# A change to a kernel

A Trainium2 kernel in Tile for eight cores. Each change is traced through the code before it is run; then its result is given, and at the end why.

## The inputs

From the reference program:

~~~python
D_MODEL = 1024
BATCH = 1
SEQ = 1024
DEPTH = 2
N_MIXERS = 2
RMS_EPS = 1e-6
SB_HEADS = 8
SB_HEAD_DIM = D_MODEL // SB_HEADS
SB_WIDTH = SB_HEADS * SB_HEAD_DIM
Q_BLOCK = 128
HG_HEAD_K = 128
HG_HEADS = D_MODEL // HG_HEAD_K
HG_HEAD_V = D_MODEL // HG_HEADS
HG_KEY_WIDTH = HG_HEADS * HG_HEAD_K
HG_VALUE_WIDTH = HG_HEADS * HG_HEAD_V
CHUNK = 64
kernel_name = "hybrid_stickbreaking_hgrn2_trunk"
_drawn_inputs = setup_float32
def setup_float32(seed: int = 0) -> dict:
    key = jax.random.key(0)
    ks = jax.random.split(key, 12)
    n_a = (DEPTH + 1) // 2
    n_b = DEPTH // 2
    def normal(k, shape, scale):
        return jax.random.normal(k, shape, jnp.float32) * scale
    return {
        "x": normal(ks[0], (BATCH, SEQ, D_MODEL), 1.0),
        "sb_norm": 1.0 + normal(ks[1], (n_a, D_MODEL), 0.02),
        "sb_w_in": normal(ks[2], (n_a, D_MODEL, 4 * SB_WIDTH), D_MODEL ** -0.5),
        "sb_q_gain": 1.0 + normal(ks[3], (n_a, SB_HEAD_DIM), 0.02),
        "sb_k_gain": 1.0 + normal(ks[4], (n_a, SB_HEAD_DIM), 0.02),
        "sb_w_out": normal(ks[5], (n_a, SB_WIDTH, D_MODEL), SB_WIDTH ** -0.5),
        "hg_norm": 1.0 + normal(ks[6], (n_b, D_MODEL), 0.02),
        "hg_w_in": normal(ks[7], (n_b, D_MODEL, 2 * HG_KEY_WIDTH + 2 * HG_VALUE_WIDTH), D_MODEL ** -0.5),
        "hg_o_gain": 1.0 + normal(ks[8], (n_b, HG_HEAD_V), 0.02),
        "hg_w_out": normal(ks[9], (n_b, HG_VALUE_WIDTH, D_MODEL), HG_VALUE_WIDTH ** -0.5),
        "hg_lb_logits": normal(ks[10], (DEPTH, HG_KEY_WIDTH), 0.1),
    }
def setup_float32(seed=0):
    import zlib
    import numpy as np
    out = dict(_drawn_inputs(seed))
    spreads = {}
    factors = {'sb_norm': 4.118,
     'sb_q_gain': 8.0,
     'sb_k_gain': 8.0,
     'hg_norm': 3.879,
     'hg_o_gain': 5.51,
     'hg_lb_logits': 8.0}
    for name, (base, spread) in spreads.items():
        noise = np.random.default_rng([zlib.crc32(name.encode()), seed]).standard_normal(out[name].shape)
        drawn = base * np.exp(spread * noise) if base else spread * noise
        out[name] = __import__('jax').numpy.asarray(drawn.astype(out[name].dtype))
    for name, factor in factors.items():
        out[name] = (out[name] * factor).astype(out[name].dtype)
    return out
def setup_inputs():
    return {k: jnp.asarray(v).astype(jnp.bfloat16) for k, v in setup_float32(0).items()}
~~~

## The kernel

This version passes the check below.

~~~python
import contextlib
import numpy as np
import ml_dtypes
import concourse.bass as bass
from concourse import mybir
BF = mybir.dt.bfloat16
F32 = mybir.dt.float32
F16 = mybir.dt.float16
U16 = mybir.dt.uint16
ALU = mybir.AluOpType
AF = mybir.ActivationFunctionType
NPBF = ml_dtypes.bfloat16
EPS = 1e-6
SEQ = 1024
LEVELS = (1, 2, 4, 8, 16, 32, 64)
PIECES = ((0, 2), (2, 2), (4, 2), (6, 1), (7, 1))
def input_shard_spec():
    eight = ("core_a", "core_b", "hbm")
    return {
        "sb_w_out": (None, None, eight),
        "hg_w_out": (None, None, eight),
        "hg_lb_logits": (None, eight),
    }
def level_masks():
    m = np.zeros((128, len(LEVELS), 64), np.float32)
    s = np.arange(128)
    for li, b in enumerate(LEVELS):
        odd = np.concatenate([np.arange(o, o + b) for o in range(b, 128, 2 * b)])
        m[:, li, :] = (s[:, None] // b + 1 == odd[None, :] // b) & ((s[:, None] // b) % 2 == 0)
    return m.reshape(128, -1)
def interleave(*streams):
    left = [[s, n, 0] for s, n in streams]
    while left:
        left.sort(key=lambda e: (e[2] + 0.5) / e[1])
        e = left[0]
        e[2] += 1
        try:
            next(e[0])
        except StopIteration:
            left.remove(e)
def kernel(tc, ins, outs):
    nc = tc.nc
    out = outs[0]
    pe, act, dve, pool, sp = nc.tensor, nc.scalar, nc.vector, nc.gpsimd, nc.sync
    with contextlib.ExitStack() as st:
        cst = st.enter_context(tc.sbuf_pool(name="cst", bufs=1))
        big = st.enter_context(tc.sbuf_pool(name="big", bufs=1))
        wk = st.enter_context(tc.sbuf_pool(name="wk", bufs=2))
        pZ = st.enter_context(tc.psum_pool(name="pZ", bufs=1))
        pT = st.enter_context(tc.psum_pool(name="pT", bufs=1))
        pO = st.enter_context(tc.psum_pool(name="pO", bufs=1))
        pX = st.enter_context(tc.psum_pool(name="pX", bufs=3))
        pY = st.enter_context(tc.psum_pool(name="pY", bufs=2))
        def const(name, arr, eng, dt):
            t = cst.tile(list(arr.shape), dt, name=name)
            eng.dma_start(out=t[:], in_=nc.inline_tensor(arr, name="tab_" + name)[:])
            return t
        pid = sp.partition_id()
        x = ins["x"][0]
        xt = [big.tile([128, 1024], BF, name="xt%d" % b, tag="xt%d" % (b % 6)) for b in range(8)]
        eye = np.eye(128, dtype=np.float32)
        IB = const("IB", eye.astype(NPBF), sp, BF)
        G = cst.tile([32, 128], BF, name="G")
        dve.memset(G[:], 0.0)
        act.dma_start(out=G[0:8, :], in_=ins["sb_norm"][0].rearrange("(k p) -> k p", p=128))
        act.dma_start(out=G[8:16, :], in_=ins["hg_norm"][0].rearrange("(k p) -> k p", p=128))
        act.dma_start(out=G[16:17, :], in_=ins["sb_q_gain"][:, :])
        act.dma_start(out=G[17:18, :], in_=ins["sb_k_gain"][:, :])
        act.dma_start(out=G[18:19, :], in_=ins["hg_o_gain"][:, :])
        act.dma_start(out=G[19:21, :], in_=ins["hg_lb_logits"][:, :])
        sp.dma_start(out=xt[0][:], in_=x[0:128, :])
        W1r = big.tile([128, 8, 4, 128], BF, name="W1r", tag="Wr")
        w1v = ins["sb_w_in"][0].rearrange("(k p) (j c) -> p k j c", p=128, j=4)
        for k in range(8):
            sp.dma_start(out=W1r[:, k], in_=w1v[:, k, :, bass.ds(pid * 128, 128)])
        for b in range(1, 8):
            sp.dma_start(out=xt[b][:], in_=x[b * 128:b * 128 + 128, :])
        neg = np.where(np.arange(128)[None, :] >= np.arange(128)[:, None], -1e30, 0.0)
        NEG = const("NEG", neg.astype(np.float32).astype(NPBF), sp, BF)
        xc = big.tile([128, 8, 128], BF, name="xc")
        sp.dma_start(out=xc[:], in_=x.rearrange("(b p) d -> p b d", p=128)[:, :, bass.ds(pid * 128, 128)])
        Wo1 = big.tile([128, 8, 128], BF, name="Wo1")
        sp.dma_start(out=Wo1[:], in_=ins["sb_w_out"][0].rearrange("(k p) c -> p k c", p=128))
        W2r = big.tile([128, 8, 4, 128], BF, name="W2r", tag="Wr")
        w2v = ins["hg_w_in"][0].rearrange("(k p) (j c) -> p k j c", p=128, j=4)
        for k in range(8):
            sp.dma_start(out=W2r[:, k], in_=w2v[:, k, :, bass.ds(pid * 128, 128)])
        LM = const("LM", level_masks().astype(NPBF), sp, BF)
        Wo2 = big.tile([128, 8, 128], BF, name="Wo2")
        sp.dma_start(out=Wo2[:], in_=ins["hg_w_out"][0].rearrange("(k p) c -> p k c", p=128))
        mh = cst.tile([128, 8], F32, name="mh")
        dve.memset(mh[:], -0.5)
        onesb = cst.tile([128, 1], BF, name="onesb")
        dve.memset(onesb[:], 1.0)
        ones32 = cst.tile([128, 128], F32, name="ones32")
        dve.memset(ones32[:], 1.0)
        oga = [big.tile([128, 8, n * 128], BF, name="oga%d" % p) for p, (_, n) in enumerate(PIECES)]
        u2a = [big.tile([128, 8, n * 130], U16, name="u2a%d" % p) for p, (_, n) in enumerate(PIECES)]
        o2a = [big.tile([128, 8, n * 128], BF, name="o2a%d" % p) for p, (_, n) in enumerate(PIECES)]
        oua = [big.tile([128, 8, n * 128], BF, name="oua%d" % p) for p, (_, n) in enumerate(PIECES)]
        msg = [big.tile([128, n * 130], U16, name="msg%d" % p) for p, (_, n) in enumerate(PIECES)]
        cc = st.enter_context(tc.collective(
            replica_groups=[list(range(8))], sems=4 * len(PIECES),
            shared_outs=[t[:] for t in oga + u2a + o2a + oua]))
        semq = list(cc.sems)
        def gather(dst, src):
            s = semq.pop(0)
            inc = cc.remote_dma_broadcast_einops(dst, src, remote_sem=s, repeat="R p f -> S p R f")
            cc.wait_inc(s, inc, acquire=[dst])
        def rstd(ss, n, cols, tag):
            m = wk.tile([128, cols], F32, name="rm" + tag)
            dve.tensor_scalar(m[:], ss, 1.0 / n, EPS, ALU.mult, ALU.add)
            r = wk.tile([128, cols], F32, name="rr" + tag)
            pool.tensor_tensor(r[:], m[:], mh[:, 0:cols], ALU.pow)
            return r
        I16 = cst.tile([128, 128], F16, name="I16")
        dve.tensor_copy(I16[:], IB[:])
        I32 = cst.tile([128, 128], F32, name="I32")
        act.copy(I32[:], IB[:])
        pgn = pT.tile([128, 32], BF, name="pgn", tag="T")
        pe.transpose(pgn[:], G[:], IB[0:32, 0:32])
        gf = cst.tile([128, 32], F32, name="gf")
        dve.tensor_copy(gf[:], pgn[:])
        ld = cst.tile([128, 2], F32, name="ld")
        dve.tensor_tensor(ld[:, 0:1], gf[:, 20:21], gf[:, 19:20], ALU.subtract)
        dve.tensor_tensor(ld[:, 1:2], gf[:, 19:20], gf[:, 20:21], ALU.subtract)
        lb = cst.tile([128, 2], F32, name="lb")
        act.activation(lb[:], ld[:], AF.Sigmoid)
        W1 = big.tile([128, 8, 512], F16, name="W1")
        W2 = big.tile([128, 8, 512], F16, name="W2")
        def scale_w(dst, src, g0):
            for k in range(8):
                dve.tensor_scalar(dst[:, k, :], src[:, k].rearrange("p j c -> p (j c)"),
                                  gf[:, g0 + k:g0 + k + 1], None, ALU.mult)
        xT = [big.tile([128, 8, 128], BF, name="xT%d" % b) for b in range(8)]
        rx = {}
        qT = big.tile([128, SEQ], F16, name="qT")
        kT = big.tile([128, SEQ], F16, name="kT")
        V = big.tile([128, 8, 128], BF, name="V")
        scale = 128.0 ** -0.5
        def prep(b):
            px = pX.tile([128, 8, 128], BF, name="px", tag="X")
            for k in range(8):
                pe.transpose(px[:, k, :], xt[b][:, k * 128:(k + 1) * 128], IB[:])
            dve.tensor_copy(xT[b][:, 0:4, :], px[:, 0:4, :])
            act.copy(xT[b][:, 4:8, :], px[:, 4:8, :])
            jx = wk.tile([128, 1024], BF, name="jx")
            ssx = wk.tile([128, 1], F32, name="ssx")
            act.activation(jx[:], xt[b][:], AF.Square, accum_out=ssx[:])
            m = wk.tile([128, 1], F32, name="rmx")
            dve.tensor_scalar(m[:], ssx[:], 1.0 / 1024, EPS, ALU.mult, ALU.add)
            rx[b] = big.tile([128, 1], F32, name="rx%d" % b)
            pool.tensor_tensor(rx[b][:], m[:], mh[:, 0:1], ALU.pow)
        silg = {}
        def proj1(b):
            pj = pX.tile([128, 512], F32, name="pj", tag="X")
            for k in range(8):
                pe.matmul(pj[:], lhsT=xT[b][:, k, :], rhs=W1[:, k, :], start=k == 0, stop=k == 7)
            yield
            r = rx[b]
            ssq = wk.tile([128, 2], F32, name="ssq")
            jk = wk.tile([128, 256], BF, name="jk")
            for i in range(2):
                act.activation(jk[:, i * 128:i * 128 + 128], pj[:, i * 128:i * 128 + 128], AF.Square,
                               scale=r[:], accum_out=ssq[:, i:i + 1])
            qk = wk.tile([128, 256], F16, name="qk")
            dve.tensor_scalar(qk[:], pj[:, 0:256], r[:], None, ALU.mult)
            sg = wk.tile([128, 128], F16, name="sg")
            act.activation(sg[:], pj[:, 384:512], AF.Sigmoid, scale=r[:])
            act.activation(V[:, b, :], pj[:, 256:384], AF.Copy, scale=r[:])
            rq = rstd(ssq[:], 128, 2, "q")
            yield
            silg[b] = big.tile([128, 128], F16, name="silg%d" % b)
            dve.scalar_tensor_tensor(silg[b][:], pj[:, 384:512], r[:], sg[:], ALU.mult, ALU.mult)
            dg = wk.tile([128, 2, 128], F16, name="dg")
            pt = pY.tile([128, 2, 128], F32, name="pt", tag="Y")
            for i in range(2):
                dve.tensor_scalar(dg[:, i, :], I16[:], rq[:, i:i + 1], None, ALU.mult)
                pe.matmul(pt[:, i, :], lhsT=qk[:, i * 128:i * 128 + 128], rhs=dg[:, i, :], start=True, stop=True)
            sl = slice(b * 128, b * 128 + 128)
            act.activation(qT[:, sl], pt[:, 0, :], AF.Copy, scale=gf[:, 16:17])
            dve.tensor_scalar(kT[:, sl], pt[:, 1, :], gf[:, 17:18], None, ALU.mult)
            yield
        def attend(b, og):
            L = (b + 1) * 128
            C = wk.tile([128, SEQ], F32, name="C")
            P = wk.tile([128, SEQ + 1], F32, name="P")
            w = wk.tile([128, SEQ], BF, name="w")
            wT = wk.tile([128, SEQ], BF, name="wT")
            dve.memset(P[:, L:L + 1], 1.0)
            parts = [(s, min(512, L - s)) for s in range(0, L, 512)][::-1]
            for s, n in parts:
                z = pZ.tile([128, 512], F32, name="z", tag="Z")
                last = s + n == L
                pe.matmul(z[:, 0:n], lhsT=qT[:, L - 128:L], rhs=kT[:, s:s + n], start=True, stop=not last)
                if last:
                    pe.matmul(z[:, n - 128:n], lhsT=IB[:], rhs=NEG[:], start=False, stop=True)
                act.activation(C[:, s:s + n], z[:, 0:n], AF.Sigmoid, scale=-scale)
                cr = C[:, s:s + n][:, ::-1]
                dve.tensor_tensor_scan(P[:, s:s + n][:, ::-1], cr, cr, 1.0 if last else P[:, s + n:s + n + 1],
                                       ALU.mult, ALU.bypass)
                pool.tensor_tensor(w[:, s:s + n], P[:, s + 1:s + n + 1], P[:, s:s + n], ALU.subtract)
                yield
            po = pO.tile([128, 128], F32, name="po", tag="O")
            first = True
            for s, n in parts:
                pw = pT.tile([128, 512], BF, name="pw", tag="T")
                for i in range(0, n, 128):
                    pe.transpose(pw[:, i:i + 128], w[:, s + i:s + i + 128], IB[:])
                act.copy(wT[:, s:s + n], pw[:, 0:n])
                for i in range(0, n, 128):
                    blk = (s + i) // 128
                    pe.matmul(po[:], lhsT=wT[:, s + i:s + i + 128], rhs=V[:, blk, :],
                              start=first, stop=(s == 0 and i == n - 128))
                    first = False
                yield
            ot = wk.tile([128, 128], BF, name="ot")
            dve.tensor_tensor(ot[:], po[:], silg[b][:], ALU.mult)
            pgt = pT.tile([128, 128], BF, name="pgt", tag="T")
            pe.transpose(pgt[:], ot[:], IB[:])
            act.copy(og, pgt[:])
            yield
        def attention(p):
            b0, nb = PIECES[p]
            og = big.tile([128, nb * 128], BF, name="og%d" % p)
            for b in range(b0, b0 + nb):
                yield from attend(b, og[:, (b - b0) * 128:(b - b0) * 128 + 128])
            gather(oga[p][:], og[:])
            yield
        S = [big.tile([128, 128], F32, name="S%d" % i) for i in range(2)]
        S16 = [big.tile([128, 128], F16, name="SH%d" % i) for i in range(2)]
        def layer2(p):
            b0, NB = PIECES[p]
            PT = NB * 128
            ph = pX.tile([128, PT], F32, name="ph", tag="X")
            for r in range(8):
                pe.matmul(ph[:], lhsT=Wo1[:, r, :], rhs=oga[p][:, r, :], start=r == 0, stop=False)
            for i in range(NB):
                pe.matmul(ph[:, i * 128:i * 128 + 128], lhsT=xc[:, b0 + i, :], rhs=IB[:],
                          start=False, stop=i == NB - 1)
            h = msg[p][:, 0:PT].bitcast(F16)
            sqh = wk.tile([128, PT], BF, name="sqh")
            act.activation(sqh[:], ph[:], AF.Square)
            dve.tensor_copy(h, ph[:])
            yield
            pss = pY.tile([128, NB], F32, name="pss", tag="Y")
            for i in range(NB):
                pe.matmul(pss[:, i:i + 1], lhsT=sqh[:, i * 128:i * 128 + 128], rhs=onesb[:], start=True, stop=True)
            act.copy(msg[p][:, PT:].bitcast(F32), pss[:])
            gather(u2a[p][:], msg[p][:])
            yield
            ua = u2a[p][:, :, 0:PT].bitcast(F16)
            sr = wk.tile([128, NB], F32, name="sr")
            dve.tensor_reduce(sr[:], u2a[p][:, :, PT:].bitcast(F32).rearrange("p r b -> p b r"),
                              mybir.AxisListType.X, ALU.add)
            rh = rstd(sr[:], 1024, NB, "h")
            pf = pX.tile([128, 2, PT], F32, name="pf", tag="X")
            pq = pX.tile([128, 2, PT], F32, name="pq", tag="X")
            def project(dst, j):
                for k in range(8):
                    pe.matmul(dst, lhsT=W2[:, k, j * 128:j * 128 + 128], rhs=ua[:, k, :],
                              start=k == 0, stop=k == 7)
            project(pf[:, 0, :], 1)
            rd = wk.tile([128, NB, 128], F32, name="rd")
            prb = pY.tile([128, PT], F32, name="prb", tag="Y")
            for i in range(NB):
                dve.tensor_scalar(rd[:, i, :], I32[:], rh[:, i:i + 1], None, ALU.mult)
            pe.matmul(prb[:], lhsT=ones32[:], rhs=rd[:].rearrange("p b t -> p (b t)"), start=True, stop=True)
            rb = wk.tile([128, PT], F32, name="rb")
            act.copy(rb[:], prb[:])
            yield
            tf = wk.tile([128, PT], F32, name="tf")
            dve.tensor_tensor(tf[:], pf[:, 0, :], rb[:], ALU.mult)
            sf = wk.tile([128, PT], F32, name="sf")
            act.activation(sf[:], tf[:], AF.Sigmoid)
            project(pq[:, 0, :], 0)
            project(pq[:, 1, :], 3)
            yield
            T = [wk.tile([128, PT >> l], F32, name="T%d" % l) for l in range(8)]
            dve.tensor_scalar(T[0][:], sf[:], lb[:, 1:2], lb[:, 0:1], ALU.mult, ALU.add)
            QK = wk.tile([128, 2, PT], F16, name="QK")
            dve.tensor_scalar(QK[:, 1, :], T[0][:], -1.0, 1.0, ALU.mult, ALU.add)
            for l in range(7):
                tv = T[l][:].rearrange("p (n c) -> p n c", c=2)
                pool.tensor_tensor(T[l + 1][:], tv[:, :, 0], tv[:, :, 1], ALU.mult)
            tq = wk.tile([128, 2, PT], F16, name="tq")
            dve.tensor_tensor(tq[:], pq[:], rb[:].unsqueeze(1).broadcast_to([128, 2, PT]), ALU.mult)
            sq2 = wk.tile([128, 2, PT], F16, name="sq2")
            act.activation(sq2[:], tq[:], AF.Sigmoid)
            qg = wk.tile([128, 2, PT], F16, name="qg")
            dve.tensor_tensor(qg[:], tq[:], sq2[:], ALU.mult)
            q0 = qg[:, 0, :]
            dve.tensor_tensor(QK[:, 0, :], q0, T[0][:], ALU.mult)
            yield
            for i in range(NB):
                for k in range(8):
                    pe.matmul(pf[:, 1, i * 128:i * 128 + 128], lhsT=ua[:, k, i * 128:i * 128 + 128],
                              rhs=W2[:, k, 256:384], start=k == 0, stop=k == 7)
            iv = wk.tile([128, PT], F16, name="iv")
            for i in range(NB):
                act.activation(iv[:, i * 128:i * 128 + 128], pf[:, 1, i * 128:i * 128 + 128], AF.Copy,
                               scale=rh[:, i:i + 1])
            yield
            ps = [pX.tile([128, 7, 64], F32, name="ps", tag="X") for _ in range(NB)]
            pd = pY.tile([128, NB, 128], F32, name="pd", tag="Y")
            for c in range(NB):
                sl = slice(c * 128, c * 128 + 128)
                pe.matmul(pd[:, c, :], lhsT=QK[:, 1, sl], rhs=q0[:, sl], start=True, stop=True)
            SD = wk.tile([128, NB, 128], BF, name="SD")
            for l, b in enumerate(LEVELS):
                for c in range(NB):
                    sl = slice(c * 128, c * 128 + 128)
                    qv = QK[:, 0, sl].rearrange("p (n c b) -> p n c b", c=2, b=b)
                    pe.matmul(ps[c][:, l, :], lhsT=QK[:, 1, sl], rhs=qv[:, :, 1, :], start=True, stop=True)
                n = PT // (2 * b)
                tv = T[l][:].rearrange("p (n c) -> p n c", c=2)
                for e in range(2):
                    v = QK[:, e, :].rearrange("p (n c b) -> p n c b", c=2, b=b)[:, :, 1 - e, :]
                    dve.tensor_tensor(v, v, tv[:, :, e].unsqueeze(2).broadcast_to([128, n, b]), ALU.mult)
                if l == 0:
                    dve.tensor_tensor(SD[:], pd[:], IB[:].unsqueeze(1).broadcast_to([128, NB, 128]), ALU.mult)
                yield
            po = pY.tile([128, PT], F32, name="po2", tag="Y")
            for c in range(NB):
                g = b0 + c
                sl = slice(c * 128, c * 128 + 128)
                SM = wk.tile([128, 7, 64], BF, name="SM")
                dve.tensor_tensor(SM[:], ps[c][:], LM[:].rearrange("p (l t) -> p l t", l=7), ALU.mult)
                pe.matmul(po[:, sl], lhsT=iv[:, sl], rhs=SD[:, c, :], start=True, stop=False)
                for l, b in enumerate(LEVELS):
                    ov = po[:, sl].rearrange("p (n c b) -> p n c b", c=2, b=b)[:, :, 1, :]
                    pe.matmul(ov, lhsT=iv[:, sl], rhs=SM[:, l, :], start=False, stop=(l == 6 and g == 0))
                if g:
                    pe.matmul(po[:, sl], lhsT=S16[g % 2][:], rhs=QK[:, 0, sl], start=False, stop=True)
                yield
                if g < 7:
                    pk = pX.tile([128, 128], F16, name="pk", tag="X")
                    pe.transpose(pk[:], QK[:, 1, sl], I16[:])
                    KT = wk.tile([128, 128], F16, name="KT")
                    act.copy(KT[:], pk[:])
                    pU = pX.tile([128, 128], F32, name="pU", tag="X")
                    pe.matmul(pU[:], lhsT=KT[:], rhs=iv[:, sl], start=True, stop=True)
                    Sn = S[(g + 1) % 2]
                    if g:
                        dve.scalar_tensor_tensor(Sn[:], S[g % 2][:], T[7][:, c:c + 1], pU[:], ALU.mult, ALU.add)
                    else:
                        dve.tensor_copy(Sn[:], pU[:])
                    act.copy(S16[(g + 1) % 2][:], Sn[:])
                    yield
            sq = wk.tile([128, PT], BF, name="sq")
            act.activation(sq[:], po[:], AF.Square)
            og2 = wk.tile([128, PT], F32, name="og2")
            dve.tensor_tensor(og2[:], po[:], qg[:, 1, :], ALU.mult)
            pn = pY.tile([128, NB], F32, name="pn", tag="Y")
            for i in range(NB):
                pe.matmul(pn[:, i:i + 1], lhsT=sq[:, i * 128:i * 128 + 128], rhs=onesb[:], start=True, stop=True)
            ro = rstd(pn[:], 128, NB, "o")
            yield
            dr = wk.tile([128, NB, 128], F32, name="dr")
            for i in range(NB):
                dve.tensor_scalar(dr[:, i, :], I32[:], ro[:, i:i + 1], None, ALU.mult)
            pr = pY.tile([128, PT], F32, name="pr", tag="Y")
            pe.matmul(pr[:], lhsT=ones32[:], rhs=dr[:].rearrange("p b t -> p (b t)"), start=True, stop=True)
            o2g = big.tile([128, PT], BF, name="o2g%d" % p)
            dve.scalar_tensor_tensor(o2g[:], og2[:], gf[:, 18:19], pr[:], ALU.mult, ALU.mult)
            gather(o2a[p][:], o2g[:])
            yield
            pz = pX.tile([128, NB, 128], F32, name="pz", tag="X")
            for i in range(NB):
                sl = slice(i * 128, i * 128 + 128)
                for rr in range(8):
                    pe.matmul(pz[:, i, :], lhsT=o2a[p][:, rr, sl], rhs=Wo2[:, rr, :], start=rr == 0, stop=False)
                pe.matmul(pz[:, i, :], lhsT=h[:, sl], rhs=I16[:], start=False, stop=True)
            ob = big.tile([128, PT], BF, name="ob%d" % p)
            act.copy(ob[:], pz[:].rearrange("p b t -> p (b t)"))
            gather(oua[p][:], ob[:])
            for i in range(NB):
                g = b0 + i
                sp.dma_start(out=out[0, g * 128:g * 128 + 128, :].rearrange("p (r c) -> p r c", c=128),
                             in_=oua[p][:, :, i * 128:i * 128 + 128])
            yield
        def load(lo, hi):
            for b in range(lo, hi):
                prep(b)
                if b == 0:
                    scale_w(W1, W1r, 0)
                yield from proj1(b)
        def run(g):
            for _ in g:
                pass
        run(load(0, 2))
        interleave((load(2, 4), 6), (attention(0), 7))
        run(load(4, 8))
        scale_w(W2, W2r, 8)
        n = len(PIECES)
        for p in range(n):
            streams = [(layer2(p), 26)]
            if p + 1 < n:
                streams.append((attention(p + 1), 14 if p + 1 < 3 else 7))
            interleave(*streams)
~~~

## The check

Each version is built for the chip and then run in the instruction-level simulator with its race detector on. The run must end, and the outputs must be finite and agree with the reference within bounds. A version can fail by a data race, a semaphore race, a deadlock, NaN or inf, wrong values, a read of memory that it has not written, or a refusal by the build. The simulator fills memory that was never written with NaN and refuses most reads of bytes that still belong to an earlier tile. Tile gives a tile its slot at its first write; tiles of one tag take their slots in the order in which the code first writes them, while other ready work may be reordered; a deadlock over slots is found when the kernel is built.

## Change 1, to the kernel above

~~~diff
--- before.py
+++ after.py
@@ -28,16 +28,24 @@
         odd = np.concatenate([np.arange(o, o + b) for o in range(b, 128, 2 * b)])
         m[:, li, :] = (s[:, None] // b + 1 == odd[None, :] // b) & ((s[:, None] // b) % 2 == 0)
     return m.reshape(128, -1)
-def interleave(*streams):
-    left = [[s, n, 0] for s, n in streams]
-    while left:
-        left.sort(key=lambda e: (e[2] + 0.5) / e[1])
-        e = left[0]
-        e[2] += 1
+def weave(streams):
+    begun, done, live = {}, {}, []
+    waiting = dict(streams)
+    while waiting or live:
+        for name in list(waiting):
+            gen, start = waiting[name]
+            t = start(done, begun)
+            if t is not None:
+                begun[name] = t
+                live.append([t, name, gen])
+                del waiting[name]
+        live.sort(key=lambda e: e[0])
+        e = live[0]
         try:
-            next(e[0])
+            e[0] += next(e[2])
         except StopIteration:
-            left.remove(e)
+            done[e[1]] = e[0]
+            live.remove(e)
 def kernel(tc, ins, outs):
     nc = tc.nc
     out = outs[0]
@@ -156,7 +164,7 @@
             pj = pX.tile([128, 512], F32, name="pj", tag="X")
             for k in range(8):
                 pe.matmul(pj[:], lhsT=xT[b][:, k, :], rhs=W1[:, k, :], start=k == 0, stop=k == 7)
-            yield
+            yield 0.9
             r = rx[b]
             ssq = wk.tile([128, 2], F32, name="ssq")
             jk = wk.tile([128, 256], BF, name="jk")
@@ -169,7 +177,7 @@
             act.activation(sg[:], pj[:, 384:512], AF.Sigmoid, scale=r[:])
             act.activation(V[:, b, :], pj[:, 256:384], AF.Copy, scale=r[:])
             rq = rstd(ssq[:], 128, 2, "q")
-            yield
+            yield 0.7
             silg[b] = big.tile([128, 128], F16, name="silg%d" % b)
             dve.scalar_tensor_tensor(silg[b][:], pj[:, 384:512], r[:], sg[:], ALU.mult, ALU.mult)
             dg = wk.tile([128, 2, 128], F16, name="dg")
@@ -180,7 +188,7 @@
             sl = slice(b * 128, b * 128 + 128)
             act.activation(qT[:, sl], pt[:, 0, :], AF.Copy, scale=gf[:, 16:17])
             dve.tensor_scalar(kT[:, sl], pt[:, 1, :], gf[:, 17:18], None, ALU.mult)
-            yield
+            yield 0.4
         def attend(b, og):
             L = (b + 1) * 128
             C = wk.tile([128, SEQ], F32, name="C")
@@ -200,7 +208,7 @@
                 dve.tensor_tensor_scan(P[:, s:s + n][:, ::-1], cr, cr, 1.0 if last else P[:, s + n:s + n + 1],
                                        ALU.mult, ALU.bypass)
                 pool.tensor_tensor(w[:, s:s + n], P[:, s + 1:s + n + 1], P[:, s:s + n], ALU.subtract)
-                yield
+                yield 0.8
             po = pO.tile([128, 128], F32, name="po", tag="O")
             first = True
             for s, n in parts:
@@ -213,20 +221,20 @@
                     pe.matmul(po[:], lhsT=wT[:, s + i:s + i + 128], rhs=V[:, blk, :],
                               start=first, stop=(s == 0 and i == n - 128))
                     first = False
-                yield
+                yield 0.8
             ot = wk.tile([128, 128], BF, name="ot")
             dve.tensor_tensor(ot[:], po[:], silg[b][:], ALU.mult)
             pgt = pT.tile([128, 128], BF, name="pgt", tag="T")
             pe.transpose(pgt[:], ot[:], IB[:])
             act.copy(og, pgt[:])
-            yield
+            yield 0.8
         def attention(p):
             b0, nb = PIECES[p]
             og = big.tile([128, nb * 128], BF, name="og%d" % p)
             for b in range(b0, b0 + nb):
                 yield from attend(b, og[:, (b - b0) * 128:(b - b0) * 128 + 128])
             gather(oga[p][:], og[:])
-            yield
+            yield 0.1
         S = [big.tile([128, 128], F32, name="S%d" % i) for i in range(2)]
         S16 = [big.tile([128, 128], F16, name="SH%d" % i) for i in range(2)]
         def layer2(p):
@@ -242,13 +250,13 @@
             sqh = wk.tile([128, PT], BF, name="sqh")
             act.activation(sqh[:], ph[:], AF.Square)
             dve.tensor_copy(h, ph[:])
-            yield
+            yield 1.2
             pss = pY.tile([128, NB], F32, name="pss", tag="Y")
             for i in range(NB):
                 pe.matmul(pss[:, i:i + 1], lhsT=sqh[:, i * 128:i * 128 + 128], rhs=onesb[:], start=True, stop=True)
             act.copy(msg[p][:, PT:].bitcast(F32), pss[:])
             gather(u2a[p][:], msg[p][:])
-            yield
+            yield 3.0
             ua = u2a[p][:, :, 0:PT].bitcast(F16)
             sr = wk.tile([128, NB], F32, name="sr")
             dve.tensor_reduce(sr[:], u2a[p][:, :, PT:].bitcast(F32).rearrange("p r b -> p b r"),
@@ -268,14 +276,14 @@
             pe.matmul(prb[:], lhsT=ones32[:], rhs=rd[:].rearrange("p b t -> p (b t)"), start=True, stop=True)
             rb = wk.tile([128, PT], F32, name="rb")
             act.copy(rb[:], prb[:])
-            yield
+            yield 1.5
             tf = wk.tile([128, PT], F32, name="tf")
             dve.tensor_tensor(tf[:], pf[:, 0, :], rb[:], ALU.mult)
             sf = wk.tile([128, PT], F32, name="sf")
             act.activation(sf[:], tf[:], AF.Sigmoid)
             project(pq[:, 0, :], 0)
             project(pq[:, 1, :], 3)
-            yield
+            yield 1.0
             T = [wk.tile([128, PT >> l], F32, name="T%d" % l) for l in range(8)]
             dve.tensor_scalar(T[0][:], sf[:], lb[:, 1:2], lb[:, 0:1], ALU.mult, ALU.add)
             QK = wk.tile([128, 2, PT], F16, name="QK")
@@ -291,7 +299,7 @@
             dve.tensor_tensor(qg[:], tq[:], sq2[:], ALU.mult)
             q0 = qg[:, 0, :]
             dve.tensor_tensor(QK[:, 0, :], q0, T[0][:], ALU.mult)
-            yield
+            yield 1.5
             for i in range(NB):
                 for k in range(8):
                     pe.matmul(pf[:, 1, i * 128:i * 128 + 128], lhsT=ua[:, k, i * 128:i * 128 + 128],
@@ -300,7 +308,7 @@
             for i in range(NB):
                 act.activation(iv[:, i * 128:i * 128 + 128], pf[:, 1, i * 128:i * 128 + 128], AF.Copy,
                                scale=rh[:, i:i + 1])
-            yield
+            yield 1.0
             ps = [pX.tile([128, 7, 64], F32, name="ps", tag="X") for _ in range(NB)]
             pd = pY.tile([128, NB, 128], F32, name="pd", tag="Y")
             for c in range(NB):
@@ -319,7 +327,7 @@
                     dve.tensor_tensor(v, v, tv[:, :, e].unsqueeze(2).broadcast_to([128, n, b]), ALU.mult)
                 if l == 0:
                     dve.tensor_tensor(SD[:], pd[:], IB[:].unsqueeze(1).broadcast_to([128, NB, 128]), ALU.mult)
-                yield
+                yield 0.75
             po = pY.tile([128, PT], F32, name="po2", tag="Y")
             for c in range(NB):
                 g = b0 + c
@@ -332,7 +340,7 @@
                     pe.matmul(ov, lhsT=iv[:, sl], rhs=SM[:, l, :], start=False, stop=(l == 6 and g == 0))
                 if g:
                     pe.matmul(po[:, sl], lhsT=S16[g % 2][:], rhs=QK[:, 0, sl], start=False, stop=True)
-                yield
+                yield 0.9
                 if g < 7:
                     pk = pX.tile([128, 128], F16, name="pk", tag="X")
                     pe.transpose(pk[:], QK[:, 1, sl], I16[:])
@@ -346,7 +354,7 @@
                     else:
                         dve.tensor_copy(Sn[:], pU[:])
                     act.copy(S16[(g + 1) % 2][:], Sn[:])
-                    yield
+                    yield 0.9
             sq = wk.tile([128, PT], BF, name="sq")
             act.activation(sq[:], po[:], AF.Square)
             og2 = wk.tile([128, PT], F32, name="og2")
@@ -355,7 +363,7 @@
             for i in range(NB):
                 pe.matmul(pn[:, i:i + 1], lhsT=sq[:, i * 128:i * 128 + 128], rhs=onesb[:], start=True, stop=True)
             ro = rstd(pn[:], 128, NB, "o")
-            yield
+            yield 2.0
             dr = wk.tile([128, NB, 128], F32, name="dr")
             for i in range(NB):
                 dve.tensor_scalar(dr[:, i, :], I32[:], ro[:, i:i + 1], None, ALU.mult)
@@ -364,7 +372,7 @@
             o2g = big.tile([128, PT], BF, name="o2g%d" % p)
             dve.scalar_tensor_tensor(o2g[:], og2[:], gf[:, 18:19], pr[:], ALU.mult, ALU.mult)
             gather(o2a[p][:], o2g[:])
-            yield
+            yield 2.5
             pz = pX.tile([128, NB, 128], F32, name="pz", tag="X")
             for i in range(NB):
                 sl = slice(i * 128, i * 128 + 128)
@@ -378,23 +386,28 @@
                 g = b0 + i
                 sp.dma_start(out=out[0, g * 128:g * 128 + 128, :].rearrange("p (r c) -> p r c", c=128),
                              in_=oua[p][:, :, i * 128:i * 128 + 128])
-            yield
-        def load(lo, hi):
-            for b in range(lo, hi):
+            yield 1.0
+        def load():
+            for b in range(8):
                 prep(b)
                 if b == 0:
                     scale_w(W1, W1r, 0)
                 yield from proj1(b)
-        def run(g):
-            for _ in g:
-                pass
-        run(load(0, 2))
-        interleave((load(2, 4), 6), (attention(0), 7))
-        run(load(4, 8))
-        scale_w(W2, W2r, 8)
+                loaded.append(b)
+            scale_w(W2, W2r, 8)
+            yield 0.5
+        loaded = []
         n = len(PIECES)
+        streams = {"load": (load(), lambda done, begun: 0.0)}
         for p in range(n):
-            streams = [(layer2(p), 26)]
-            if p + 1 < n:
-                streams.append((attention(p + 1), 14 if p + 1 < 3 else 7))
-            interleave(*streams)
+            def begin_a(done, begun, p=p):
+                if p == 0:
+                    return 4.2
+                return done.get("a%d" % (p - 1))
+            def begin_l(done, begun, p=p):
+                if "a%d" % p not in done or (p and "l%d" % (p - 1) not in begun):
+                    return None
+                return max(done["a%d" % p] + 2.0, begun["l%d" % (p - 1)] + 8.0 if p else 0.0)
+            streams["a%d" % p] = (attention(p), begin_a)
+            streams["l%d" % p] = (layer2(p), begin_l)
+        weave(streams)
~~~

### Trace

1. The hunks in diff order.
 - `interleave` becomes `weave`: a host-side scheduler that holds a time per stream and always resumes the smallest time.
 - Every bare `yield` in `proj1`, `attend`, `attention` and `layer2` becomes a cost. No instruction changes inside those bodies.
 - `load(lo, hi)` becomes a single `load()` over eight blocks. `scale_w(W2, W2r, 8)` moves from straight-line code into its tail, followed by `yield 0.5`.
 - `run(...)` and the pairwise interleaves go. Eleven streams are handed to `weave`, with start rules `begin_a` and `begin_l`. The tags affected by the new mixing are X (3 slots), Y (2), Z, T, O (1 each) and the `wk` tags (2). `semq` is popped in a new order.

2. How `weave` emits code. `e[0] += next(e[2])` runs the generator up to its next yield, then adds the yielded cost. A stream at time t emits its next section when t is the smallest live time. Python emission order is the order in which Tile sees writes and reads, so any reader must be emitted after its writer.

3. Load timeline. Each block costs 0.9 + 0.7 + 0.4 = 2.0. The first section of block b (`prep(b)` and the `pj` matmuls) is emitted at 2b, the second at 2b + 0.9, and the third (`silg`, `qT`, `kT`) at 2b + 1.6. Block 0 therefore runs at 0, 0.9, 1.6; block 3 at 6.0, 6.9, 7.6; block 7 at 14.0, 14.9, 15.6. After block 7's last yield the time is 16.0, and that resumption emits `loaded.append(b)` and `scale_w(W2, W2r, 8)`.

4. Attention timeline. `begin_a` returns 4.2 for p = 0. For b = 0 and b = 1, `parts` has one entry, so `attend` yields 0.8 three times, 2.4 each. With `yield 0.1` the total is 4.9, and `done["a0"]` is 9.1. Then a1 (blocks 2, 3) runs 9.1 to 14.0. a2 has two parts per block, 4.0 each plus 0.1, so it runs 14.0 to 22.1.
 Are `silg`, `qT`, `kT` and `V` emitted before use? Block 1's last section is at 3.6, before 4.2. Block 3's is at 7.6, before a1 starts at 9.1. Block 5's is at 11.6, before 14.0. Blocks 6 and 7 finish by 15.6, before 22.1. All `silg[b]` keys exist; this closes.

5. Layer 2 for p = 0. `begin_l` returns `max(done["a0"] + 2.0, 0.0)` = 11.1.
 - At 11.1: `ph` matmuls from `Wo1`, `oga[0]`, `xc`; then +1.2.
 - At 12.3: `pss` and `gather(u2a[p][:], msg[p][:])`; then +3.0.
 - At 15.3: `project(pf[:, 0, :], 1)`.

 `oga[0]` is gathered at a0's last section, emitted at 9.0, so the first section is sound.

6. Who writes W2 before the 15.3 section? `project` reads `lhsT=W2[:, k, j * 128:j * 128 + 128]` with j = 1. The only writer of `W2` is `scale_w(W2, W2r, 8)`, whose `dve.tensor_scalar(dst[:, k, :], ...)` fills it. The DMA earlier fills `W2r`, a different tile, and `W2 = big.tile(...)` writes nothing. By step 3 the writer is emitted at 16.0.
 At the moment l0 stands at 15.3, load stands at 15.6, since its 14.9 section has run and added 0.7. The sort puts l0 first. The eight `pf` matmuls are thus emitted before any write of W2.

7. Could the margin vanish through rounding or a late start? The gap is 0.7 between 15.3 and 16.0, and 0.3 between 15.3 and load's next time 15.6; float error is far smaller. Could l0 be admitted late? a0 raises StopIteration when resumed at 9.1, and the next loop pass admits l0 with t = 11.1; load is then near 10. Nothing in `begin_l` consults `loaded`, which is only appended to. The finding stands: W2 is read before it is written.

8. Does Tile's ordering rescue it? A dependency from reader to writer exists only where the write precedes the read in the code. Here the later `scale_w` is a write after a read, so it would be ordered behind the matmuls, not ahead of them. W2 has no earlier contents and, its slot coming at its first write, no address at that point. The read is of memory never written. If it ran, uninitialised bytes are NaN and would flow through `pf` into `tf`, but the unwritten read comes first. In the code before the change, `scale_w(W2, W2r, 8)` preceded every `layer2`.

9. Remaining places: X slots. With l1 eight units behind l0, l0 holds `ps` twice from offset 9.2 to 14.45 and 15.35, while l1 first writes `pf` at its offset 4.2 and `pq` at 5.7, near l0's 12.2 and 13.7 if the offset is exactly 8. That is four tiles for three slots. Does `ps[0]` depend on a later X tile for its release? Its last reader is `SM`, which needs only level matmuls already holding slots. Those may be reordered ahead of the blocked `pq`, so this shows no certain cycle. The actual offset is larger: l1 starts at `max(14.0 + 2.0, 11.1 + 8.0)` = 19.1, so exactly 8 does apply for that pair. It stays a risk of stalling, not a proven deadlock.

10. Y slots. `po2` stays live across chunks while l1 requests `prb`. In l0, chunk 1 needs `S16` from chunk 0's `pk` and `pU`, which follow l1's `pf` and `pq` in X order. Those release after `rb`, `tq` and `iv`, and `prb` precedes `po2` in Y order. No cycle closes here.

11. State order. l0 emits `S` updates at offsets up to about 18; l1 reaches its first chunk at 8 + 14.45 = 22.45. The order of chunk states is kept. `semq` pops follow one host order shared by all cores, each gather with its own semaphore, so no semaphore is shared by two gathers.

12. Weighing. The W2 read at 15.3 against its only writer at 16.0 is certain on every schedule, because it is fixed when the code is emitted. The X-slot pressure is only possible. The uncertainty is how the read is reported: an unwritten tile read, or a build stop because the tile has no slot with its writer queued behind its reader. The forecast is a failure by a read of memory that was never written.

Verdict before the run: it reads memory that it has not written, or goes out of bounds (chance of passing: 3 in 100).

### Result

The version read memory that it had not written, or went out of bounds.

~~~text
concourse.bass_interp.WorkerFailure: Worker process crashed during simulation: 6 (exit code 1), 8 (exit code 1)
Worker 6 raised RuntimeError: Attempt to read data for sbuf tensor W2_222 (id: 57) accessed memory that's uninitialized
(The other workers' errors are in this exception's `raised`, and on stderr.)
~~~

## Trying a fix

Step 6 found it. The message's W2_222 (id 57) is the `W2` that `project(pf[:, 0, :], 1)` reads at 15.3, ahead of `scale_w(W2, W2r, 8)` at 16.0; 6 and 8 are crashed workers. The writer has to be emitted earlier; moving it to 14.0 leaves the order of all PSUM tiles alone.

~~~diff
--- before.py
+++ after.py
@@ -395,6 +395,6 @@
                 yield from proj1(b)
                 loaded.append(b)
-            scale_w(W2, W2r, 8)
-            yield 0.5
+                if b == 6:
+                    scale_w(W2, W2r, 8)
         loaded = []
         n = len(PIECES)
~~~

`scale_w` is emitted when block 6 ends at 14.0, before block 7 and 1.3 units before the first read of `W2`. `W2r` is requested long before and follows the scaling of `W1r`. The build got through with these tile orders, so the X pressure of step 9, four tiles for three slots, should still resolve. A fault later in the run could remain hidden, since the simulation stopped at this read; the chunk states and 20 semaphores recount cleanly. Chance of passing: 88 in 100.

The patched version passed the check.

The run confirms that emitting `scale_w(W2, W2r, 8)` after block 6, at 14.0, cures the fault; the patched version was not run on a chip. It gives up only `yield 0.5`, which no start rule reads, and asks the vector engine for the scaling ahead of block 7. The order still rests on the cost constants: a start rule in `begin_l` that waits for the scaling would state it outright.

## Why change 1 failed

The deciding rule is Tile's, which finds dependencies from each tile's access history as the code is emitted: a read is tied only to writes emitted before it. `begin_l` consults `a%d` and `l%d`, never the load. In the passing kernel the straight-line `scale_w(W2, W2r, 8)` stood before every `layer2`.

A chip would also multiply by weights not yet written (not run): the code orders the multiplication ahead of the only write of its weights.

The trace in hindsight. Steps 3, 5 and 6 decided it. Step 10 opens with a false statement: `l1` requests `prb` at `l0`'s offset 12.2, before `po2` is first written at 14.45, as the step's own order of `prb` and `po2` says. Step 9 has two false statements. "from offset 9.2 to 14.45 and 15.35": the second `ps` is last read at 14.45 + 0.9 + 0.9 = 16.25; 15.35 is the `pk`/`pU` section. "The actual offset is larger": 19.1 − 11.1 = 8.0 exactly, as the same sentence then admits.

Step 12 left open a stop in the build, on step 8's ground that the tile had no address; the simulator's message settles that the program was built and that the read had an address. The slot pressure of step 9 is in the patched version too, since 8.0 is unchanged; its pass settles the deadlock doubt for that version.

To carry over. When straight-line setup moves into a generator scheduled by assumed costs, compute the emission times of each tile's writes and of the reads that need them, and check that each such write comes first. A start rule that waits for the writer makes that hold whatever the costs are.
